# A change to a kernel

A Trainium2 kernel in Tile. Each change is traced through the code before it is run; then its result is given, and at the end why.

## The inputs

From the reference program:

~~~python
D_MODEL = 1024
BATCH = 1
SEQ = 1024
DEPTH = 1
MEM_LEN = 256
EPS = 1e-6
GLA_HEADS = 4
GLA_DK = 64
GLA_DV = 128
GLA_RANK = 16
GLA_TAU = 16.0
GLA_CHUNK = 64
SWA_HEADS = 8
SWA_KV_HEADS = 2
SWA_DH = 64
WINDOW = 128
REL_BUCKETS = 32
REL_MAX_DIST = 128
CROSS_HEADS = 4
CROSS_DH = D_MODEL // CROSS_HEADS
D_FF = 2816
CONV_WIDTH = 3
GLA_KW = GLA_HEADS * GLA_DK
GLA_VW = GLA_HEADS * GLA_DV
SWA_QW = SWA_HEADS * SWA_DH
SWA_KVW = SWA_KV_HEADS * SWA_DH
D_MIX = GLA_VW + SWA_QW
IN_SPLITS = (GLA_KW, GLA_KW, GLA_VW, GLA_VW, GLA_RANK, SWA_QW, SWA_KVW, SWA_KVW)
D_IN = 2320
kernel_name = "hybrid_gla_swa_parallel_heads"
_drawn_inputs = setup_inputs
def setup_inputs(seed: int = 0) -> dict:
    key = jax.random.key(seed)
    ks = jax.random.split(key, 24)
    f32 = jnp.float32
    def nrm(k, shape, scale):
        return jax.random.normal(k, shape, f32) * scale
    def gain(k, shape):
        return 1.0 + 0.02 * jax.random.normal(k, shape, f32)
    return {
        "x": nrm(ks[0], (BATCH, SEQ, D_MODEL), 1.0),
        "mem": nrm(ks[1], (BATCH, MEM_LEN, D_MODEL), 1.0),
        "norm_mix": gain(ks[2], (DEPTH, D_MODEL)),
        "w_in": nrm(ks[3], (DEPTH, D_MODEL, D_IN), D_MODEL ** -0.5),
        "w_alpha": nrm(ks[4], (DEPTH, GLA_RANK, GLA_KW), GLA_RANK ** -0.5),
        "b_alpha": nrm(ks[5], (DEPTH, GLA_KW), 0.1),
        "gla_gain": gain(ks[6], (DEPTH, GLA_DV)),
        "rel_bias": nrm(ks[7], (REL_BUCKETS, SWA_HEADS), 0.5),
        "sinks": nrm(ks[8], (DEPTH, SWA_HEADS), 0.5),
        "w_out": nrm(ks[9], (DEPTH, D_MIX, D_MODEL), D_MIX ** -0.5),
        "norm_cross": gain(ks[10], (DEPTH, D_MODEL)),
        "norm_mem": gain(ks[11], (DEPTH, D_MODEL)),
        "w_q_c": nrm(ks[12], (DEPTH, D_MODEL, D_MODEL), D_MODEL ** -0.5),
        "w_k_c": nrm(ks[13], (DEPTH, D_MODEL, D_MODEL), D_MODEL ** -0.5),
        "w_v_c": nrm(ks[14], (DEPTH, D_MODEL, D_MODEL), D_MODEL ** -0.5),
        "w_o_c": nrm(ks[15], (DEPTH, D_MODEL, D_MODEL), D_MODEL ** -0.5),
        "norm_ffn": gain(ks[16], (DEPTH, D_MODEL)),
        "w_up": nrm(ks[17], (DEPTH, D_MODEL, 2 * D_FF), D_MODEL ** -0.5),
        "conv_w": nrm(ks[18], (DEPTH, CONV_WIDTH, 2 * D_FF), CONV_WIDTH ** -0.5),
        "conv_b": nrm(ks[19], (DEPTH, 2 * D_FF), 0.01),
        "w_down": nrm(ks[20], (DEPTH, D_FF, D_MODEL), D_FF ** -0.5),
        "norm_final": gain(ks[21], (D_MODEL,)),
    }
def setup_inputs(seed=0):
    import zlib
    import numpy as np
    out = dict(_drawn_inputs(seed))
    spreads = {}
    factors = {'norm_mix': 3.032,
     'b_alpha': 2.792,
     'gla_gain': 6.208,
     'sinks': 28.939,
     'norm_cross': 8.0,
     'norm_mem': 8.0,
     'norm_ffn': 12.017,
     'conv_b': 24.029,
     'norm_final': 7.523}
    for name, (base, spread) in spreads.items():
        noise = np.random.default_rng([zlib.crc32(name.encode()), seed]).standard_normal(out[name].shape)
        drawn = base * np.exp(spread * noise) if base else spread * noise
        out[name] = __import__('jax').numpy.asarray(drawn.astype(out[name].dtype))
    for name, factor in factors.items():
        out[name] = (out[name] * factor).astype(out[name].dtype)
    return out
~~~

## The kernel

This version passes the check below. Parts that the changes do not touch are left out, as marked.

~~~python
import itertools
import math
from contextlib import ExitStack, contextmanager
import numpy as np
import concourse.bass as bass
import concourse.tile as tile
from concourse import mybir
from concourse.masks import make_identity
F32 = mybir.dt.float32
F32R = mybir.dt.float32r
BF16 = mybir.dt.bfloat16
I32 = mybir.dt.int32
AF = mybir.ActivationFunctionType
ALU = mybir.AluOpType
PSUM = bass.MemoryType.PSUM
DRAM = bass.MemoryType.DRAM
P = 128
T = 1024
D = 1024
NT = T // P
NK = D // P
MEM = 256
# ... lines 23 to 26 left out
NREL = 383
NW = 6
NPLAIN = 2
AHEAD = 2
# ... lines 31 to 44 left out
class Layer:
# ... lines 46 to 62 left out
    def stage(self, shape=(P, NK, P)):
        return self.wnew("st", shape, F32, 3)
# ... lines 65 to 73 left out
    def bank(self, role):
        return self.psum.tile([P, 512], F32, name=self.name("ps" + role), tag=role, bufs=self.roles[role])
    def split(self, src, hi, lo, gain=None):
        nc = self.nc
        if gain is None:
            h = nc.scalar.copy(out=hi, in_=src)
            l = nc.vector.tensor_tensor(out=lo, in0=src, in1=hi.bitcast(F32), op=ALU.subtract)
        else:
            h = nc.scalar.mul(out=hi, in_=src, mul=gain)
            l = nc.vector.scalar_tensor_tensor(out=lo, in0=src, scalar=gain, in1=hi.bitcast(F32),
                                               op0=ALU.mult, op1=ALU.subtract)
        return h, l
    def load(self, pieces, shape=(P, NK, P), alloc=None, parts=1, gains=None):
        st = self.fetch(pieces, shape)
        if gains is not None:
            self.nc.vector.tensor_tensor(out=st, in0=st, in1=gains.unsqueeze(2).to_broadcast(list(shape)),
                                         op=ALU.mult)
# ... lines 91 to 93 left out
        for c in range(0, shape[1], n):
            self.split(st[:, c:c + n], hi[:, c:c + n], lo[:, c:c + n])
        return hi, lo
    def fetch(self, pieces, shape=(P, NK, P)):
        st = self.stage(shape)
        for dst, src in pieces:
            self.fetched = self.nc.sync.dma_start(out=dst(st), in_=src)
        return st
    @staticmethod
    def columns(w, c0):
        return [(lambda t: t, w.rearrange("(kt p) c -> p kt c", p=P)[:, :, c0:c0 + P])]
    def load_cols(self, w, c0, gains=None):
        return self.load(self.columns(w, c0), gains=gains)
    def mm3(self, out, lh, ll, rh, rl, start, stop):
        mm = self.nc.tensor.matmul
        mm(out, lhsT=lh, rhs=rh, start=start, stop=False)
        mm(out, lhsT=lh, rhs=rl, start=False, stop=False)
        mm(out, lhsT=ll, rhs=rh, start=False, stop=stop)
    def proj_t(self, w, act, evac, order=range(NK), role="F"):
        hi, lo = w
        order = list(order)
        for h in range(2):
# ... lines 116 to 119 left out
            evac(slice(512 * h, 512 * h + 512), ps)
# ... lines 121 to 127 left out
    def rsqrt_steps(self, dst, ssq, n, width):
# ... lines 129 to 132 left out
        def guess():
            nc.vector.tensor_scalar(out=v, in0=ssq, scalar1=1.0 / n, scalar2=EPS, op0=ALU.mult, op1=ALU.add)
            nc.scalar.activation(out=t, in_=v, func=AF.Ln)
            nc.scalar.activation(out=y, in_=t, func=AF.Exp, scale=-0.5)
        def newton():
            nc.vector.tensor_tensor(out=t, in0=y, in1=y, op=ALU.mult)
            nc.vector.tensor_tensor(out=t, in0=t, in1=v, op=ALU.mult)
            nc.vector.tensor_scalar(out=t, in0=t, scalar1=-0.5, scalar2=1.5, op0=ALU.mult, op1=ALU.add)
            nc.vector.tensor_tensor(out=dst, in0=y, in1=t, op=ALU.mult)
        return guess, newton
    def sumsq(self, src, acc, n):
        junk = self.const.tile([P, T], BF16, name=self.name("junk"), tag="junk", bufs=1)
        self.nc.scalar.activation(out=junk[:, :n], in_=src, func=AF.Square, accum_out=acc)
    def broadcast_rows(self, cols, bc, halves=(0, 1), role="O"):
        nc = self.nc
        for h in halves:
            ps = self.bank(role)
            for i in range(4):
                nc.tensor.matmul(ps[:, i * P:(i + 1) * P], rhs=self.ident, start=True, stop=True,
                                 lhsT=cols[:, 4 * h + i:4 * h + i + 1].to_broadcast([P, P]))
            nc.scalar.copy(out=bc[:, 512 * h:512 * h + 512], in_=ps)
    def rstd_half(self, r, sq, half):
        ps = self.bank("O")
        for i in range(4 * half, 4 * half + 4):
            self.nc.tensor.matmul(ps[:, i:i + 1], lhsT=sq[:, i * P:(i + 1) * P], rhs=self.ones[:, 0:1],
                                  start=True, stop=True)
        sl = slice(4 * half, 4 * half + 4)
# ... lines 160 to 169 left out
    def act_set(self, s, after):
        with self.tc.issue_after(after.ins):
            self.nc.scalar.preload_act_table_set(s)
    def constants(self):
# ... lines 174 to 179 left out
        rows = [("norm_mix", a["norm_mix"], 8), ("norm_mem", a["norm_mem"], 8), ("norm_cross", a["norm_cross"], 8),
                ("norm_ffn", a["norm_ffn"], 8), ("gla_gain", a["gla_gain"], 1), ("conv_b", a["conv_b"], 44),
# ... lines 182 to 185 left out
        self.vec_at = 0
    def vectors(self, group, new, queue):
        nc, base = self.nc, self.vec_at
        v = new("vrows", [P, P], bufs=2)
        at = 0
        for nm, src, n in group:
            queue.dma_start(out=v[at:at + n, :], in_=src.rearrange("o (n p) -> (o n) p", p=P))
            self.col[nm] = base + at
            at += n
        ps = self.bank("O")
        nc.tensor.transpose(ps[:, :at], v[:at, :], self.ident[:at, :at])
        nc.vector.tensor_copy(out=self.vec[:, base:base + at], in_=ps[:, :at])
# ... lines 198 to 209 stand in the diff
        return self.vec[:, c:c + n]
    def v(self, nm, i=0):
        c = self.col[nm] + i
        return self.vec[:, c:c + 1]
    def swa_bias(self, new):
        nc, a = self.nc, self.a
        oh = new("prob", [BUCKETS + 1, NREL], bufs=4)
        nc.sync.dma_start(out=oh, in_=a["onehot"])
        rel = self.small("rel", [BUCKETS + 1, 8], bufs=1)
        nc.vector.memset(rel[BUCKETS:BUCKETS + 1], NEG)
        nc.sync.dma_start(out=rel[:BUCKETS], in_=a["rel_bias"])
        ps = self.bank("O")
# ... lines 222 to 227 left out
        for g in range(2):
            hs = slice(4 * g, 4 * g + 4)
            nc.sync.dma_start(out=skew[hs].rearrange("h (q i) -> h q i", i=NREL),
                              in_=line[hs].unsqueeze(1).to_broadcast([4, P, NREL]))
        src = skew[:, 127:127 + P * (NREL - 1)].rearrange("h (q i) -> q h i", i=NREL - 1)
        self.bias = [new("bias", [P, 4, 256], bufs=2) for _ in range(2)]
        for g in range(2):
            nc.sync.dma_start(out=self.bias[g], in_=src[:, 4 * g:4 * g + 4, 0:256])
# ... lines 236 to 245 left out
        nc.vector.tensor_scalar(out=self.nsink, in0=self.sink, scalar1=-1.0, scalar2=None, op0=ALU.mult)
# ... lines 247 to 263 left out
        parts = [[new("wg", [P, 3, MEM], F32R, 8) for _ in range(2)] for _ in range(3)]
# ... lines 265 to 275 left out
    def memory_parts(self, new):
# ... lines 277 to 281 left out
        weights, banks, keys = {}, [], []
        def room():
            return new("la", [P, 2, 512], F32R, 2)
        def save(t, src, ds, part):
            def high():
                nc.scalar.copy(out=t[:, 0], in_=src)
            def low():
                nc.vector.tensor_tensor(out=t[:, 1], in0=src, in1=t[:, 0].bitcast(F32), op=ALU.subtract)
                for q, d in enumerate(ds):
                    dst = d.rearrange("p (s x m) -> p s x m", s=2, x=2)[:, :, part]
                    nc.gpsimd.dma_start(out=dst, in_=t[:, :, q * MEM:(q + 1) * MEM].bitcast(F32))
            return high, low
        def prepare(n):
            if n < 8:
                c, k = 2 * (n // 4), 2 * (n % 4)
                shape, pieces = (P, 2, 512), [(lambda t: t, wv[:, k:k + 2, 256 * c:256 * c + 512])]
            else:
                shape, pieces = (P, NK, P), self.columns(a["w_k_c"][0], (n - 8) * P)
            st = self.fetch(pieces, shape)
            def high():
                weights[n] = self.wslot("wh", shape), self.wslot("wl", shape)
                nc.scalar.copy(out=weights[n][0], in_=st)
            def low():
                nc.vector.tensor_tensor(out=weights[n][1], in0=st, in1=weights[n][0].bitcast(F32), op=ALU.subtract)
            return high, low
        def multiply(n):
            wh, wl = weights.pop(n)
            if n < 8:
                c, k = 2 * (n // 4), 2 * (n % 4)
                if k == 0:
                    banks[:] = [self.bank("O") for _ in range(2)]
                for i in range(2):
                    tk = slice(i * P, (i + 1) * P)
                    for q in range(2):
                        self.mm3(banks[i], mh[k + q][:, tk], ml[k + q][:, tk], wh[:, q], wl[:, q], k + q == 0,
                                 k + q == NK - 1)
                if k < NK - 2:
                    return []
                (h0, l0), (h1, l1) = (save(room(), banks[i], (v_d[c], v_d[c + 1]), i) for i in range(2))
# ... lines 321 to 334 left out
    def load_row(self, i, keep, new):
        t = keep("gr", (P, T), bufs=4) if i < 4 else new("prob", (P, T), bufs=4)
        self.nc.sync.dma_start(out=t, in_=self.a["x"][0, i * P:(i + 1) * P, :])
        return t
    def save_x(self, new):
        self.xt_d = self.dram.tile([NK, P, T], F32, name="xt_d")
        for k, (hi, lo) in enumerate(self.x):
            for h in range(2):
                sl = slice(512 * h, 512 * h + 512)
# ... lines 344 to 346 left out
    def row_weights(self, cols, ks=range(NK), alloc=None):
# ... lines 348 to 351 left out
        for g in range(ks.start, ks.stop, step):
            m = min(step, ks.stop - g)
            pieces, at = [], 0
            for c0, c in cols:
                pieces.append((lambda t, at=at, c=c: t[:, :, at:at + c], w[:, g:g + m, c0:c0 + c]))
                at += c
# ... lines 358 to 361 left out
    def row_tile(self, i, weights, evac, role="F"):
        n, hs, ls = weights
        ps = self.bank(role)
        tk = slice(i * P, (i + 1) * P)
        for k, (xh, xl) in enumerate(self.x):
            self.mm3(ps[:, :n], xh[:, tk], xl[:, tk], hs[k], ls[k], k == 0, k == NK - 1)
        evac(i, ps)
    def rows_a(self, keep, new):
        nc = self.nc
        self.ga = keep("ga", [P, NT, 16])
        self.sv = new("sv", [P, NT, P])
        self.gva = keep("gva", [P, NT, P])
        def evac(i, ps):
            r = self.rstd[:, i:i + 1]
            nc.scalar.mul(out=self.ga[:, i], in_=ps[:, 0:16], mul=r)
            for d, c in ((self.sv, 16), (self.gva, 144)):
                nc.vector.tensor_scalar(out=d[:, i], in0=ps[:, c:c + P], scalar1=r, scalar2=None, op0=ALU.mult)
# ... lines 379 to 381 left out
        def load_weights(k0, k1):
            st, at = self.stage((P, k1 - k0, n)), 0
            for c0, c in cols:
                nc.sync.dma_start(out=st[:, :, at:at + c], in_=w[:, k0:k1, c0:c0 + c])
                at += c
            return st
        hs, ls = [None] * NK, [None] * NK
        def split_weights(st, k0, k1):
            hi, lo = (self.wslot("w", (P, k1 - k0, n)) for _ in range(2))
            for k in range(k0, k1):
                hs[k], ls[k] = hi[:, k - k0], lo[:, k - k0]
                self.split(st[:, k - k0], hs[k], ls[k], self.v("norm_mix", k))
        xr = [self.load_row(0, keep, new)]
        st = [load_weights(0, 3), load_weights(3, 6)]
        xr.append(self.load_row(1, keep, new))
        st.append(load_weights(6, 8))
        xr += [self.load_row(i, keep, new) for i in range(2, NT)]
# ... lines 399 to 404 left out
        def transposed(i, k):
            tk = slice(i * P, (i + 1) * P)
            ps = self.bank("S").rearrange("p (k t) -> p k t", k=4)
            for q in range(4):
                nc.tensor.transpose(ps[:, q], xr[i][:, (k + q) * P:(k + q + 1) * P], self.ident)
            self.split(ps, xh[:, k:k + 4, tk], xl[:, k:k + 4, tk])
# ... lines 411 to 414 left out
        def products(ps, i, ks):
            tk = slice(i * P, (i + 1) * P)
            for k in ks:
                self.mm3(ps[:, :n], xh[:, k, tk], xl[:, k, tk], hs[k], ls[k], k == 0, k == NK - 1)
        e = mybir.EngineType
        with self.tc.manual_schedule(engines={e.PE, e.DVE, e.Activation}):
            transposed(0, 0)
            split_weights(st[0], 0, 3)
            transposed(0, 4)
            for i in range(NT):
                ps = self.bank("FO"[i % 2])
                cuts = (0, 3, 6, NK) if i == 0 else (0, NK)
                for k0, k1 in zip(cuts, cuts[1:]):
                    if i == 0 and k0:
                        split_weights(st[k0 // 3], k0, k1)
# ... lines 430 to 440 left out
    def rows_b(self, new, weights, between):
        n, hs, ls = weights
        self.gvb = [new("gvb", [P, 2, 384], bufs=4) for _ in range(NT // 2)]
        def part(ps, i, ks):
            tk = slice(i * P, (i + 1) * P)
            for k in ks:
                xh, xl = self.x[k]
                self.mm3(ps[:, :n], xh[:, tk], xl[:, tk], hs[k], ls[k], k == 0, k == NK - 1)
        def evac(i, ps):
            self.nc.vector.tensor_scalar(out=self.gvb[i // 2][:, i % 2], in0=ps[:, :n],
                                         scalar1=self.rstd[:, i:i + 1], scalar2=None, op0=ALU.mult)
# ... lines 452 to 457 left out
        for i in range(3, NT):
            b = self.bank("F")
            part(b, i, range(NK))
            evac(i, b)
            next(between, None)
    def gla_v(self, i, h):
        return self.gva[:, i] if h == 0 else self.gvb[i // 2][:, i % 2, P * (h - 1):P * h]
    def gate_silu(self, after):
        with self.tc.issue_after(after.ins):
            for t in self.gr:
                last = self.nc.scalar.activation(out=t, in_=t, func=AF.Silu)
        self.act_set(EXP_LN, last)
    def cols_in(self, t, w, scale):
        for _ in self.cols_parts(t, w, scale):
            pass
        return t
    def cols_parts(self, t, w, scale):
        hi, lo = w
        for h in range(2):
            sl = slice(512 * h, 512 * h + 512)
            ps = self.bank("F")
# ... lines 479 to 481 left out
            self.nc.vector.scalar_tensor_tensor(out=t[:, sl], in0=ps, scalar=scale, in1=self.rstd_bc[:, sl],
                                                op0=ALU.mult, op1=ALU.mult)
            yield
    def cols_gla(self, keep):
        w = self.a["w_in"][0]
        self.gk, self.gq, self.gr = [], [], []
        first = [self.load_cols(w, 256, self.mix_gains(0, NK))]
        def parts():
            for tiles, tag, c0, n, scale in ((self.gk, "gk", 256, 2, 1.0), (self.gq, "gq", 0, 2, 0.125),
                                             (self.gr, "gr", 1024, 4, 1.0)):
                for t in range(n):
                    dst = keep(tag, bufs=n)
                    tiles.append(dst)
                    weights = first.pop(0) if first else None
                    if weights is None and tiles is self.gk:
                        with self.tc.issue_after(self.masked.ins):
                            weights = self.load_cols(w, c0 + P * t, self.mix_gains(0, NK))
                    elif weights is None:
                        weights = self.load_cols(w, c0 + P * t, self.mix_gains(0, NK))
                    yield from self.cols_parts(dst, weights, scale)
# ... lines 502 to 511 left out
    def gla_gates(self, keep, new):
# ... lines 513 to 520 left out
        nc.vector.tensor_tensor(out=wal[64:96], in0=wf[64:96], in1=wal[64:96].bitcast(F32), op=ALU.subtract)
# ... lines 522 to 526 left out
        nc.vector.tensor_tensor(out=gs[:, :, 32:48], in0=self.ga, in1=gs[:, :, 0:16].bitcast(F32), op=ALU.subtract)
        at = new("prob", [96, T], F32R, 4)
        halves = [slice(0, 512), slice(512, 1024)]
        for h in range(2):
            ps = self.bank("S")
            for i in range(4):
                nc.tensor.transpose(ps[:96, i * P:(i + 1) * P], gs[:, 4 * h + i].bitcast(F32), self.ident)
            nc.vector.tensor_copy(out=at[:, halves[h]], in_=ps[:96])
        self.la = [keep("gr", bufs=4) for _ in range(2)]
        self.b = [keep("gr", bufs=4) for _ in range(2)]
# ... lines 537 to 539 left out
        for t in range(2):
            e = new("prob", [P, T], bufs=4)
            for sl in halves:
                ps = self.bank("S")
                nc.tensor.matmul(ps, lhsT=wal[:, t * P:(t + 1) * P], rhs=at[:, sl], start=True, stop=True)
# ... lines 545 to 547 left out
                nc.vector.scalar_tensor_tensor(out=self.la[t][:, sl], in0=ps, scalar=0.0, in1=e[:, sl], op0=ALU.min,
                                               op1=ALU.subtract)
            nc.vector.tensor_tensor_scan(out=self.b[t], data0=run, data1=self.la[t], initial=0.0, op0=ALU.mult,
# ... lines 551 to 554 left out
    def gla_decay_keys(self, keep):
        nc = self.nc
        self.ke = keep("ke", [P, 4, 2, 256])
        for t in range(2):
            b, d = self.chunks(self.b[t]), self.la[t]
            nc.vector.tensor_tensor(out=self.chunks(d), in0=b[:, :, 63:64].to_broadcast([P, 16, 64]), in1=b,
                                    op=ALU.subtract)
            nc.scalar.activation(out=d, in_=d, func=AF.Exp, scale=1.0 / 16)
            nc.vector.tensor_tensor(out=d, in0=d, in1=self.gk[t], op=ALU.mult)
            en = self.ke[:, 2 * t:2 * t + 2].rearrange("p g i c -> p (g i c)")
            nc.scalar.activation(out=en, in_=self.b[t], func=AF.Exp, scale=-1.0 / 16)
            nc.vector.tensor_tensor(out=self.gk[t], in0=self.gk[t], in1=en, op=ALU.mult)
# ... lines 567 to 574 left out
    def gla_decay_queries(self, keep):
        nc = self.nc
        self.dec = keep("dec", [P, 2, 16])
        for t in range(2):
# ... lines 579 to 581 left out
            nc.vector.tensor_tensor(out=self.gq[t], in0=self.gq[t], in1=eb, op=ALU.mult)
    def swa_fill(self, keep):
        columns = self.cols_gla(keep)
        def parts():
            for n in range(16):
                if n == 4:
                    self.gla_decay_keys(keep)
                elif n in (6, 7):
                    for g in (2 * n - 12, 2 * n - 11):
                        self.gla_key_rows(g)
                elif n == 8:
                    self.gla_decay_queries(keep)
                next(columns)
                yield
        return parts()
    def gla(self, new, prepare, multiply):
        nc = self.nc
        mixes = self.swa_mix()
        high, low, out = {}, {}, {}
        def weights(*parts):
            for n in parts:
                high[n], low[n] = prepare(n)
                if 6 <= n < 14:
                    with self.tc.issue_after(self.fetched.ins):
                        next(mixes)
        def splits(*parts):
            weights(*parts)
            for n in parts:
                high[n]()
                low[n]()
        def parts(*which):
            for n in which:
                out[n] = multiply(n)
        def read(n):
            for f in out[n]:
# ... lines 617 to 634 stand in the diff
            states = self.gla_states(2, states[4], sums, new, newton)
# ... lines 636 to 643 stand in the diff
            parts(4, 5)
            weights(6)
            r, newton = self.gla_norm(po, new, high[6])
            states = self.gla_states(4, states[4], sums, new, newton)
            o = self.gla_scaled(po, r, new)
            low[6]()
# ... lines 650 to 659 stand in the diff
            weights(10)
            r, newton = self.gla_norm(po, new, high[10])
            states = self.gla_states(6, states[4], sums, new, newton)
            o = self.gla_scaled(po, r, new)
            low[10]()
            self.gla_mask(pa)
            read(8)
            read(9)
# ... lines 668 to 680 stand in the diff
            read(12)
            r, newton = self.gla_norm(po, new, high[15])
            low[15]()
            newton()
            read(13)
            o = self.gla_scaled(po, r, new)
            parts(15)
            read(14)
            read(15)
            gated = self.gla_gated(6, o, new)
            self.gla_split(6, gated)
        for u in range(2):
            for h in range(2):
# ... lines 694 to 696 left out
    def gla_state_sums(self, i):
        ps = [self.bank("S").rearrange("p (q t v) -> p q t v", q=2, t=2) for _ in range(2)]
        for q in range(2):
            for t in range(2):
                for c, p in ((0, 0), (1, 1), (0, 1), (1, 0)):
                    h = 2 * t + p
                    self.nc.tensor.matmul(ps[c][64 * p:64 * p + 64, q, t],
                                          lhsT=self.ke[64 * c:64 * c + 64, i // 2, q, 64 * h:64 * h + 64],
                                          rhs=self.gla_v(i + q, h)[64 * c:64 * c + 64], start=True, stop=True)
        return ps
    def gla_states(self, i, state, ps, new, between=None):
        nc = self.nc
        states = [state]
        for n in range(4):
            if n == 2 and between:
                between()
            nxt = new("S", [P, 2, P], bufs=5)
            for t in range(2):
                nc.vector.scalar_tensor_tensor(out=nxt[:, t], in0=state[:, t],
                                               scalar=self.dec[:, t, 2 * i + n:2 * i + n + 1],
                                               in1=ps[n % 2][:, n // 2, t], op0=ALU.mult, op1=ALU.add)
            state = nxt
            states.append(nxt)
# ... lines 720 to 755 stand in the diff
        for p in range(2):
            sq = new("lse", [P, 512], bufs=2).rearrange("p (n v) -> p n v", n=4)
            nc.scalar.activation(out=sq, in_=po[p], func=AF.Square)
            nc.vector.tensor_reduce(out=ssq[:, 4 * p:4 * p + 4], in_=sq, axis=mybir.AxisListType.X, op=ALU.add)
        if after:
            after()
        r = self.small("grs", [P, 8])
        guess, newton = self.rsqrt_steps(r, ssq, P, 8)
        guess()
        return r, newton
    def gla_scaled(self, po, r, new):
        o = [new("o", [P, 4, P], bufs=2) for _ in range(2)]
        for n in range(4):
            for p in range(2):
                self.scaled = self.nc.scalar.mul(out=o[p][:, n], in_=po[p][:, n], mul=r[:, 4 * p + n:4 * p + n + 1])
        return o
    def gla_gated(self, i, o, new):
        nc = self.nc
        tk = slice(i * P, (i + 2) * P)
        gated = []
        for u in range(2):
            pt = self.bank("S").rearrange("p (t q) -> p t q", t=2)
            for t in range(2):
# ... lines 779 to 787 stand in the diff
        sl = slice((i % 4) * P, (i % 4 + 2) * P)
        for u in range(2):
            hi, lo = self.og[u][i // 4]
            self.split(gated[u], hi[:, :, sl], lo[:, :, sl])
    def swa(self, new, fill):
        nc = self.nc
        self.ow_d = self.dram.tile([2, 2, 2, P, T], F32, name="ow_d")
        with self.tc.manual_schedule(engines={mybir.EngineType.PE}):
            probs, last = self.swa_softmax(0, new)
            for b in range(NT):
                done = probs
                if b < NT - 1:
                    probs, last = self.swa_softmax(b + 1, new)
                next(fill)
                pts = self.swa_transposed(b, done, new)
                next(fill)
                self.swa_values(b, pts, new)
        return last
# ... lines 806 to 809 left out
    def swa_softmax(self, b, new):
        nc = self.nc
        q = slice(b * P, (b + 1) * P)
        k0, nk = self.swa_keys(b)
        off = 256 - nk
        ps = [[self.bank("S").rearrange("p (t k) -> p t k", t=2) for _ in range(2)] for _ in range(2)]
        for u in range(2):
            for t in range(2):
                for g in range(2):
                    pr = slice(64 * g, 64 * g + 64)
                    nc.tensor.matmul(ps[u][g][:, t, :nk], lhsT=self.sq[2 * u + t][pr, q], rhs=self.sk[pr, k0:k0 + nk],
                                     start=True, stop=True)
        probs = []
        for u in range(2):
# ... lines 824 to 834 left out
            us = slice(4 * u, 4 * u + 4)
            nc.vector.scalar_tensor_tensor(out=nm, in0=mx, scalar=-1.0, in1=self.nsink[:, us], op0=ALU.mult,
                                           op1=ALU.min)
            den = self.small("den", [P, 4])
            for n in range(4):
                last = nc.scalar.activation(out=prob[:, n, :nk], in_=prob[:, n, :nk], func=AF.Exp,
# ... lines 841 to 843 left out
            last = nc.scalar.activation(out=es, in_=es, func=AF.Exp)
            nc.vector.tensor_tensor(out=den, in0=den, in1=es, op=ALU.add)
            nc.vector.reciprocal(out=den, in_=den)
            for n in range(4):
                nc.vector.tensor_scalar(out=prob[:, n, :nk], in0=prob[:, n, :nk], scalar1=den[:, n:n + 1],
                                        scalar2=None, op0=ALU.mult)
            probs.append(prob)
        return probs, last
    def swa_transposed(self, b, probs, new):
        nc = self.nc
        out = []
        for j in range(self.swa_keys(b)[1] // P):
            for g in range(2):
                pp = self.bank("S").rearrange("p (n q) -> p n q", n=4)
# ... lines 858 to 864 left out
    def swa_values(self, b, pts, new):
# ... lines 866 to 868 left out
        po = self.bank("O")
        for j in range(nb):
            for g in range(2):
                nc.tensor.matmul(po[64 * g:64 * g + 64], lhsT=self.sv[:, k0 // P + j, 64 * g:64 * g + 64],
                                 rhs=pts[2 * j + g], start=j == 0, stop=j == nb - 1)
        ow = [new("pts", [P, 512], F32R, 9) for _ in range(2)]
        self.split(po, *ow)
        for s, t in enumerate(ow):
            for u in range(2):
                dst = self.ow_d[s, u, b // 4].rearrange("p (t q) -> p t q", t=2)[:, :, (b % 4) * P:(b % 4 + 1) * P]
                src = t[:, 256 * u:256 * u + 256].bitcast(F32).rearrange("p (t q) -> p t q", t=2)
                nc.gpsimd.dma_start(out=dst, in_=src)
# ... lines 881 to 889 left out
    def mix_out(self, new, hcnew, o8):
        nc, a = self.nc, self.a
        tt = nc.vector.tensor_tensor
        sub, add = ALU.subtract, ALU.add
        t0, t1 = slice(0, 512), slice(512, 1024)
# ... lines 895 to 898 left out
        parts = {}
        ss = self.bc_tile("ss")
        def block(n, q, src):
# ... lines 902 to 904 left out
            self.split(src, hi, lo)
            self.qa.setdefault(n, []).append((hi, lo))
        for j in range(NK):
            c = slice(j * P, (j + 1) * P)
# ... lines 909 to 935 left out
            with self.tc.issue_after(self.turned.ins), self.tc.issue_after(self.scaled.ins):
# ... lines 937 to 946 left out
    def out_operands(self, new, hcnew):
        tt = self.nc.vector.tensor_tensor
        t0, t1 = slice(0, 512), slice(512, 1024)
# ... lines 950 to 957 left out
        def split(n, q, at, sl):
            hi, lo = pair(n, q)
            for i in range(2):
                self.split(self.oc[at + q + i][:, sl], hi[:, i], lo[:, i])
# ... lines 962 to 968 left out
        sub = ALU.subtract
# ... lines 970 to 1010 left out
    def query_sums(self, new):
        tiles = {n: [[new("sx", [P, 2, 512], F32R, 12) for _ in range(2)] for _ in range(2)] for n in ("s2", "s1", "s4")}
        for n, at, sl in (("s1", 4, slice(512, 1024)), ("s2", 0, slice(512, 1024)), ("s4", 4, slice(0, 512))):
# ... lines 1014 to 1020 left out
    def query_weights(self, h, new, b22=None):
# ... lines 1022 to 1028 left out
    def query_pair(self, weights, order, banks, tmp, o8, between=iter(())):
        nc, mm = self.nc, self.nc.tensor.matmul
# ... lines 1031 to 1037 left out
        ps, first = {}, order[1] == "4"
# ... lines 1039 to 1082 left out
    def scores(self, q, kt, g):
        ps = self.bank("S").rearrange("p (i k) -> p i k", i=2)
        for i in range(2):
            tk = slice((2 * g + i) * P, (2 * g + i + 1) * P)
# ... lines 1087 to 1089 left out
    def softmax(self, ps, g, cpnew):
# ... lines 1091 to 1094 left out
        pr = cpnew("cp", [P, 2, MEM], bufs=3)
# ... lines 1096 to 1103 left out
    def queries(self, new, tmp, cpnew, kvnew, o8):
        nc = self.nc
        q_d = self.dram.tile([2, 2, 2, P, T], F32, name="q_d")
        keep = lambda: kvnew("kt", [P, 2, 2, MEM], F32R)
        weights = self.query_weights(2, new, keep())
        sums = self.query_sums(new)
# ... lines 1110 to 1130 left out
    def cross(self, new, cpnew, o8, hcnew, q, q_d, probs, kt):
        nc, a = self.nc, self.a
        self.oc = []
        kts, vms, parts = {0: kt}, {}, {}
# ... lines 1135 to 1143 left out
        def transposed(h, g):
            if (h, g // 2) not in parts:
                parts[h, g // 2] = [new("pt", [P, 2, 512], F32R, 4) for _ in range(2)]
            pt = self.bank("TO"[g % 2]).rearrange("p (k q) -> p k q", k=2)
            pr = probs.pop((h, g))
# ... lines 1149 to 1198 left out
        first = self.out_first(plain, o8, lambda tag, shape, bufs: cpnew("cp", shape, bufs=3))
# ... lines 1200 to 1208 left out
        weights = self.out_weights(1, new)
# ... lines 1210 to 1213 left out
        for _ in early:
            pass
        for _ in middle():
# ... lines 1217 to 1247 left out
        for _ in range(2):
# ... lines 1249 to 1273 left out
    def out_pair(self, j, weights, h, tmp, role, order, between):
        nc = self.nc
        tt, mm = nc.vector.tensor_tensor, nc.tensor.matmul
# ... lines 1277 to 1280 left out
        at = dict(zip(order, (0, 1, 0, 2, 0, 2, 0) if j == 1 else (0, 1, 2, 0, 1, 2, 0)))
# ... lines 1282 to 1326 left out
    def cross_out(self, new, tmp, o8, weights, bc):
# ... lines 1328 to 1331 left out
        last = NK // 2 - 1
# ... lines 1333 to 1377 left out
        between = {0: lambda: self.rstd_half(rf, self.ss, 0), 1: lambda: next(g), 2: lambda: self.rstd_half(rf, self.ss, 1),
# ... lines 1379 to 1410 left out
        for to, t, of, u in ((x1, t1, x0, t1), (x0, t1, x0, t0), (x0, t0, x1, t1), (x1, t0, x0, t0)):
# ... lines 1412 to 1415 left out
        for n, half in which:
# ... lines 1417 to 1425 left out
    def up_plain(self, w, new, us=None):
# ... lines 1427 to 1440 left out
    def block_weights(self, w, cg, cv, wnew, halves, t14_first=False, by_dma=False):
        nc = self.nc
        tt = nc.vector.tensor_tensor
        src = w.rearrange("(kt p) c -> p kt c", p=P)
# ... lines 1445 to 1448 left out
        def parts(t, slot):
            hi, lo = slot(), slot()
            self.parted, _ = self.split(t, hi, lo)
            return [(hi[:, c:c + 4], lo[:, c:c + 4]) for c in range(0, t.shape[1], 4)]
# ... lines 1453 to 1536 left out
    def ffn_up(self, j, us, new):
# ... lines 1538 to 1540 left out
        last = nc.scalar.activation(out=yg, in_=yg, func=AF.Silu)
# ... lines 1542 to 1544 left out
    def down_loads(self, pre, hcnew):
# ... lines 1546 to 1551 left out
        def fetch(x, key, k, tile, count):
            x[key][k:k + count] = [tile[:, q] for q in range(count)]
            if x is a:
                src = self.g_d[n * key[1] + k:n * key[1] + k + count, :, 512 * key[0]:512 * key[0] + 512]
                src = src.rearrange("k p t -> p k t")
            else:
                src = self.a["w_down"][0, (n * key[0] + k) * P:(n * key[0] + k + count) * P,
# ... lines 1559 to 1573 left out
    def ffn_down(self, pre, hcnew):
        nc, n = self.nc, NJ // 2
        tt = nc.vector.tensor_tensor
        sub, add, mult = ALU.subtract, ALU.add, ALU.mult
# ... lines 1578 to 1586 left out
        def operand(src, new=None):
# ... lines 1588 to 1593 left out
        def product(ps, left, right, first, before=(), later=(), ops=(), tail=1, end=None):
            lows = {}
            def step(i, k, g, w):
                tk = slice(i * P, (i + 1) * P)
# ... lines 1598 to 1666 left out
        def finish(t, r, done, dc, todo, tc, queue=nc.gpsimd):
            def one():
# ... lines 1669 to 1710 left out
        def s1(k):
            mark = lows[max(k, AHEAD)]
# ... lines 1713 to 1727 left out
        before = [snapshot(x[i], c22[i], 4 + i, 1) for i in range(4)]
# ... lines 1729 to 1779 left out
    def run(self):
# ... lines 1781 to 1784 left out
        with xs:
            self.xnew = xs.enter_context(self.pool("xpool", "right"))
            with self.pool("keep") as keep:
                psums.enter_context(self.banks(F=2, S=4, O=2))
                self.constants()
                with self.pool("p1") as new:
# ... lines 1791 to 1800 left out
                    first = self.row_weights([(640, 384)], range(4))
# ... lines 1802 to 1819 left out
        with self.banks(F=3, S=3, T=1, O=1):
# ... lines 1821 to 1833 left out
            with self.pool("a", "right") as anew, self.pool("u", "right") as new, ExitStack() as wxs:
                with o8s:
                    with sqs:
# ... lines 1837 to 1839 left out
                        plain, first = self.plain_weights(1, hcnew), plain
# ... lines 1841 to 1890 left out
~~~

## The check

Each version is built for the chip and then run in the instruction-level simulator with its race detector on. The run must end, and the outputs must be finite and agree with the reference within bounds. A version can fail by a data race, a semaphore race, a deadlock, NaN or inf, wrong values, a read of memory that it has not written, or a refusal by the build. The simulator fills memory that was never written with NaN and refuses most reads of bytes that still belong to an earlier tile. Tile gives a tile its slot at its first write; tiles of one tag take their slots in the order in which the code first writes them, while other ready work may be reordered; a deadlock over slots is found when the kernel is built. The race detector takes semaphore waits and drains, with what follows from them, as order. Queue order serves between TensorE's matmuls and transposes, except in the row-tile case below; on another engine it does not order a compute instruction's write after an earlier compute instruction's read, whatever the distance. It also counts as data races, when nothing orders them, two engines on one PSUM bank and 32-partition quadrant, reads included; two matmuls from different row tiles of one tiling mode into one bank and quadrant; and two Pool instructions in which different Q7 cores both read or both write the same 16 partitions, the cores being counted from each operand's start partition. A wait on an engine's compute instruction covers its earlier compute instructions. Most reads of SBUF or PSUM bytes last written under another tensor's name are refused, padding included.

## Change 1, to the kernel above

~~~diff
--- before.py
+++ after.py
@@ -198,12 +198,13 @@
         self.vec_at += at
     def masks(self, keep):
         nc = self.nc
-        m = keep("mask", [P, P], F32)
-        self.mask_att = keep("mask_att", [P, P], I32)
+        m = keep("mask", [P, 64], F32)
+        self.mask_att = keep("mask_att", [P, 64], I32)
         nc.gpsimd.memset(m, 1.0)
-        nc.gpsimd.memset(m[0:64, 64:128], 0.0)
-        nc.gpsimd.affine_select(out=m, in_=m, pattern=[[1, P]], compare_op=ALU.is_ge, fill=0.0, base=0,
-                                channel_multiplier=-1)
+        for c in range(2):
+            half = m[64 * c:64 * c + 64]
+            nc.gpsimd.affine_select(out=half, in_=half, pattern=[[1, 64]], compare_op=ALU.is_ge, fill=0.0, base=0,
+                                    channel_multiplier=-1)
         nc.vector.tensor_copy(out=self.mask_att, in_=m)
     def mix_gains(self, k, n):
         c = self.col["norm_mix"] + k
@@ -617,18 +618,20 @@
                 f()
         self.og = [[tuple(self.xnew("x", [P, 2, 512], F32R, 16) for _ in range(2)) for _ in range(2)]
                    for _ in range(2)]
-        self.att2 = new("att", [P, 2, 4, P])
+        self.att2 = new("att", [P, 2, 4, 64])
         nc.gpsimd.memset(self.att2, 0.0)
         state = new("S", [P, 2, P], bufs=5)
         nc.gpsimd.memset(state, 0.0)
         with self.tc.manual_schedule(engines={mybir.EngineType.DVE, mybir.EngineType.Activation}):
             splits(0, 1, 2)
             sums, pa = self.gla_state_sums(0), self.gla_attention(0)
+            self.gla_mask(pa)
             states = self.gla_states(0, state, sums, new)
-            self.gla_mask(pa)
-            parts(0, 1)
+            parts(0)
+            po = self.gla_inside(0)
+            parts(1)
             splits(3, 4)
-            po = self.gla_products(0, states)
+            self.gla_across(0, po, states)
             sums, pa = self.gla_state_sums(2), self.gla_attention(2)
             parts(2, 3)
             r, newton = self.gla_norm(po, new)
@@ -636,8 +639,9 @@
             o = self.gla_scaled(po, r, new)
             self.gla_mask(pa)
             splits(5)
+            po = self.gla_inside(2)
             gated = self.gla_gated(0, o, new)
-            po = self.gla_products(2, states)
+            self.gla_across(2, po, states)
             sums, pa = self.gla_state_sums(4), self.gla_attention(4)
             read(3)
             self.gla_split(0, gated)
@@ -650,10 +654,12 @@
             self.gla_mask(pa)
             splits(7)
             gated = self.gla_gated(2, o, new)
-            parts(6, 7)
+            parts(6)
+            po = self.gla_inside(4)
+            parts(7)
             self.gla_split(2, gated)
             splits(8, 9)
-            po = self.gla_products(4, states)
+            self.gla_across(4, po, states)
             sums, pa = self.gla_state_sums(6), self.gla_attention(6)
             read(7)
             parts(8, 9)
@@ -668,13 +674,14 @@
             splits(11)
             gated = self.gla_gated(4, o, new)
             parts(10, 11)
+            po = self.gla_inside(6)
             splits(12)
             parts(12)
             read(10)
             self.gla_split(4, gated)
             splits(13)
             read(11)
-            po = self.gla_products(6, states)
+            self.gla_across(6, po, states)
             splits(14)
             parts(13, 14)
             weights(15)
@@ -720,36 +727,38 @@
         return states
     def gla_attention(self, i):
         nc = self.nc
-        pa = [self.bank("S").rearrange("p (n i) -> p n i", n=4) for _ in range(2)]
-        for q in range(2):
-            tk = slice((i + q) * P, (i + q + 1) * P)
-            for h in range(4):
-                t, p = h // 2, h % 2
-                pr = slice(64 * p, 64 * p + 64)
-                nc.tensor.matmul(pa[p][:, 2 * q + t], lhsT=self.gk[t][pr, tk], rhs=self.gq[t][pr, tk],
-                                 start=True, stop=True)
-        return pa
-    def gla_mask(self, pa):
-        mask = self.mask_att.unsqueeze(1).to_broadcast([P, 4, P])
-        for p in range(2):
-            self.nc.vector.copy_predicated(out=self.att2[:, p], mask=mask, data=pa[p])
-    def gla_products(self, i, states):
-        mm = self.nc.tensor.matmul
-        po = [self.bank("F").rearrange("p (n v) -> p n v", n=4) for _ in range(2)]
-        for q in range(2):
-            for t in range(2):
-                for p in range(2):
-                    first = q == t == 0
-                    mm(po[p][:, 2 * q + t], lhsT=self.att2[:, p, 2 * q + t], rhs=self.gla_v(i + q, 2 * t + p),
-                       start=first, stop=False, skip_group_check=not first)
+        pa = [self.bank("S")[:, :256].rearrange("p (n i) -> p n i", n=4) for _ in range(2)]
         for q in range(2):
             for t in range(2):
                 for c, p in ((0, 0), (1, 1), (0, 1), (1, 0)):
                     pr = slice(64 * p, 64 * p + 64)
                     c0 = (i + q) * P + 64 * c
-                    mm(po[p][64 * c:64 * c + 64, 2 * q + t], lhsT=self.gq[t][pr, c0:c0 + 64],
-                       rhs=states[2 * q + c][pr, t], start=False, stop=True, skip_group_check=q + t > 0)
+                    nc.tensor.matmul(pa[p][64 * c:64 * c + 64, 2 * q + t], lhsT=self.gk[t][pr, c0:c0 + 64],
+                                     rhs=self.gq[t][pr, c0:c0 + 64], start=True, stop=True)
+        return pa
+    def gla_mask(self, pa):
+        mask = self.mask_att.unsqueeze(1).to_broadcast([P, 4, 64])
+        for p in range(2):
+            self.nc.vector.copy_predicated(out=self.att2[:, p], mask=mask, data=pa[p])
+    def gla_inside(self, i):
+        po = [self.bank("F").rearrange("p (n v) -> p n v", n=4) for _ in range(2)]
+        for q in range(2):
+            for t in range(2):
+                for c, p in ((0, 0), (1, 1), (0, 1), (1, 0)):
+                    first, d, pr = q == t == 0, c ^ p, slice(64 * c, 64 * c + 64)
+                    self.nc.tensor.matmul(po[p][64 * d:64 * d + 64, 2 * q + t], lhsT=self.att2[pr, p, 2 * q + t],
+                                          rhs=self.gla_v(i + q, 2 * t + p)[pr], start=first, stop=False,
+                                          skip_group_check=not first)
         return po
+    def gla_across(self, i, po, states):
+        for q in range(2):
+            for t in range(2):
+                for c, p in ((0, 0), (1, 1), (0, 1), (1, 0)):
+                    pr = slice(64 * p, 64 * p + 64)
+                    c0, d = (i + q) * P + 64 * c, c ^ p
+                    self.nc.tensor.matmul(po[p][64 * d:64 * d + 64, 2 * q + t], lhsT=self.gq[t][pr, c0:c0 + 64],
+                                          rhs=states[2 * q + c][pr, t], start=False, stop=True,
+                                          skip_group_check=q + t > 0)
     def gla_norm(self, po, new, after=None):
         nc = self.nc
         ssq = self.small("gssq", [P, 8])
@@ -779,9 +788,14 @@
                 for q in range(2):
                     self.turned = nc.tensor.transpose(pt[:, t, q * P:(q + 1) * P], o[t][:, 2 * q + u], self.ident)
             g = new("eb", [P, 2, 2 * P], bufs=2)
-            for t in range(2):
-                nc.vector.scalar_tensor_tensor(out=g[:, t], in0=pt[:, t], scalar=self.v("gla_gain"),
-                                               in1=self.gr[2 * u + t][:, tk], op0=ALU.mult, op1=ALU.mult)
+            def gate(out, src, gr):
+                nc.vector.scalar_tensor_tensor(out=out, in0=src, scalar=self.v("gla_gain"), in1=gr, op0=ALU.mult,
+                                               op1=ALU.mult)
+            gate(g[:, 0], pt[:, 0], self.gr[2 * u][:, tk])
+            turned = [x.rearrange("p (q c i) -> p c q i", q=2, c=2)
+                      for x in (g[:, 1], pt[:, 1], self.gr[2 * u + 1][:, tk])]
+            for c in range(2):
+                gate(turned[0][:, c], turned[1][:, 1 - c], turned[2][:, c])
             gated.append(g)
         return gated
     def gla_split(self, i, gated):
~~~

### Trace

1. Hunks in order.
- `masks`: `mask` and `mask_att` shrink to [128, 64]. One Pool memset, then two Pool `affine_select`s on partitions 0-63 and 64-127.
- `gla`, start: `att2` becomes [P, 2, 4, 64]. `gla_mask` moves before `gla_states`; `gla_products` splits into `gla_inside` and `gla_across`, with `parts(1)` between.
- `gla`, later hunks: `gla_inside(2)`, `(4)`, `(6)` move ahead of `gla_gated(0)`, `parts(7)` and `parts(12)`.
- `gla_attention`: 64x64 products into columns 0-255 of two "S" banks.
- `gla_inside`/`gla_across`: K=64 products into two "F" banks, output half `d = c ^ p`.
- `gla_gated`: the t=1 gating is done per chunk with halves exchanged.

2. Mask contents. The old mask kept i >= j inside each 64-row chunk and zero across chunks. The new row 64c+j needs i >= j for i in 0..63. Each select has `base=0, channel_multiplier=-1` over a 64-partition operand, so the second half is right if its channel counts from the operand's start. The Trainium skill does not state the convention for this instruction. It describes flops as counted by channel from the start partition, and the check counts Q7 cores from each operand's start partition, which fits. If it were absolute, half 2 would be all zero and values would be wrong. The residual risk is small.

3. Pool cores on `m`. The memset writes partitions 64-79 with core 4; the second select writes them with core 0. Does something order them? The select reads and overwrites bytes the memset wrote, so there is a tracked RAW and WAW dependency, and Tile emits the completion wait that this case needs. The two selects touch disjoint partitions. The later `tensor_copy` is on DVE, behind both.

4. `gla_attention`. lhsT is `gk[t][64p.., c0:c0+64]`, rhs `gq` on the same rows, output `pa[p][64c:64c+64, 2q+t]`, [64, 64]. First trip q=t=0: (c,p)=(0,0) goes to bank pa[0], rows 0-63; (1,1) to pa[1], rows 64-127; (0,1) to pa[1], rows 0-63; (1,0) to pa[0], rows 64-127. The row tile is p and the bank is pa[p], so no bank receives two row tiles. Each is `start=True, stop=True`; a later start clears bits, not data. All 128 rows by 4x64 columns are written, which is exactly what `gla_mask` reads.

5. `att2`. Its memset covers the whole tile. `copy_predicated` has out, mask and data all [P, 4, 64], with one PSUM input. The sequence is mask, inside(0), mask, inside(2), mask, inside(4), mask, inside(6): every overwrite is traced after the preceding reader, so Tile holds the WAR. The unmasked entries stay zero.

6. Start flags of `gla_inside`. With q=t=0 the four (p,d) pairs are (0,0), (1,0), (1,1), (0,1), each once. So each bank half is cleared exactly once, by its first matmul. Later n=2q+t columns find clear bits and overwrite. `gla_across` then accumulates where bits are set: same p, same d, same n. Across uses `states[2*q+c]` and queries of chunk c, landing on the half d that inside filled from chunk c. The sums match.

7. Halves. po[1] holds chunk c in half 1-c. `gla_norm` and `gla_scaled` work per partition, so they are indifferent. The transpose puts the swapped halves in columns of pt[:, 1]. The view (q c i) -> c q i with `turned[1][:, 1 - c]` against `turned[2][:, c]` and out `[:, c]` restores token order. For q=1, c=0: out columns 128-191 come from pt columns 192-255, chunk 0. Correct. Shapes are all [P, 2, 64] with one PSUM operand.

8. Slots. "F" has two banks. inside(2) follows `gla_scaled` of the earlier po; inside(4) and inside(6) likewise. "S" has four: sums plus pa take four, pa is freed by the mask and sums by the states before the next pair. `gla_gated(0)` takes two after both were read. No slot cycle.

9. Row tiles inside `gla_inside`. Row tile is c, column half d. po[0] gets row tile 0 in half 0 and row tile 1 in half 1; po[1] the reverse. One bank with two row tiles, but different quadrants, so there is no conflict within the function.

10. Row tiles between inside and across. Across uses row tile p. po[0] half 1: inside row tile 1, across row tile 0. po[1] half 1: inside row tile 0, across row tile 1. Both are 64x64 tiles, same bank and quadrants. The old code used a K=128 product first, so this pairing is new. Queue order alone does not serve here, and the DVE wait for `states` does not cover inside, since the states precede inside in trace order. Is there another order?

11. What stands between on PE, in trace order: index 0, `parts(1)`; index 2, `gla_gated(0)`'s transposes; index 4, `parts(7)`; index 6, `parts(12)`. The products of `parts` have 128 contraction rows, and so do the transposes by `self.ident`. These occupy every row group, so each is in queue order with the inside matmul before it and with the across matmul after it. The Trainium skill states that matmuls start and complete in program order. That chain orders the pair.

12. Does that sequence survive scheduling? In the printed lines only DVE and Activation are under `manual_schedule`, so PE may go by priority and readiness. For index 0, `splits(0, 1, 2)` precedes the mask, so `parts(1)` is ready when inside(0) is. For index 4, `splits(7)` is traced after the mask but before inside(4). For index 2 the transposes wait for `o`, scaled on ACT before `splits(5)`, likely early. For index 6, `parts(12)` waits for `splits(12)`, traced after inside(6), while the states for 6 are finished earlier; across(6) could become ready first. In favour of the traced order: `parts(10, 11)` puts 48 matmuls on PE ahead of inside(6), time for those splits. The timing cannot be settled from the printed lines.

13. Forecast. Values, shapes, flags and slots come out right. The riskiest new access is `gla_across` writing po half 1 from the other row tile than `gla_inside`; the line that closes it is the full-array work between, `parts(1)`, the transposes, `parts(7)` and `parts(12)`. If the scheduler moves across(6) ahead of `parts(12)`, a data race would be the first failure. A pass is somewhat more likely.

Verdict before the run: it passes the check (chance of passing: 60 in 100).

### Result

The version failed with a data race.

~~~text
PsumBankConflict: PSUM bank conflict (core 0): PE WRITE(psF474_2729) and the earlier PE WRITE(psF474_2729) both use PSUM bank 6, partitions 64-95, and nothing orders them: the earlier instruction is PE instruction #1402 and engine PE is only synchronized with PE instructions through #1375. PSUM collision: two Tensor Engine matmuls from different row tiles (stationary operands at SBUF partitions 0 and 64, tiling mode 64x64) write the same PSUM bank quadrant (partitions 64-127 and 64-127) without ordering. The PE array runs different row tiles of one tiling mode concurrently; on trn2 this is NRT error 1004 (PSUM_COLLISION) at 4 or more fp32 columns per matmul and silently wrong sums at 1-2 columns.
Prior Instruction I-2744 :  PE Matmult out=[dt.float32@psF474_2729_set+33152:[[512, 64], [1, 128]]] in=[dt.float32@gvb422_2372_set+640:[[768, 64], [1, 128]], dt.float32@att452_2640_set+448:[[512, 64], [1, 64]]] start_tensor_calc=False stop_tensor_calc=False tile_size=(64, 64) tile_position=(0, 64) 
Current Instruction I-2772 :  PE Matmult out=[dt.float32@psF474_2729_set+32768:[[512, 64], [1, 128]]] in=[dt.float32@S453_2642_set+16384:[[256, 64], [1, 128]], dt.float32@gq238_1449_set+65536:[[1024, 64], [1, 64]]] start_tensor_calc=False stop_tensor_calc=True tile_size=(64, 64) tile_position=(64, 64) 
~~~

## Trying a fix

Step 10 found the pairing: PE #1402 (I-2744) is `gla_inside(0)` from row tile 0; I-2772 is `gla_across(0)` from row tile 64, both on `po[1]` partitions 64-127. Known order ends at #1375, so a repair must supply a semaphore path from `gla_inside` through DVE to every `gla_across` product.

~~~diff
--- before.py
+++ after.py
@@ -752,4 +752,8 @@
         return po
     def gla_across(self, i, po, states):
+        self.nc.vector.memset(self.att2[:, :, :, 0:1], 0.0)
+        for t in range(2):
+            heads = self.chunks(self.gq[t])[:, 2 * i:2 * i + 4, 0:1]
+            self.nc.vector.tensor_copy(out=heads, in_=heads)
         for q in range(2):
             for t in range(2):
~~~

The `memset` must wait for all 16 readers of `att2`. The copies follow it on DVE and rewrite one column of every `gq` slice that `gla_across` loads, so each product waits behind them. Values hold: the next `gla_mask` rewrites column 0's unmasked entries, and the copies are exact. The new risks are the left-out `chunks` helper and a wait cycle among DVE, PE and slots; neither looks likely, and no PSUM is added. Chance of passing: 80 in 100.

The patched version passed the check.

The pass confirms that the added semaphore order closes the reported fault and that no such race is left at the other three calls; the patched version was not run on a chip. The text before the patch says that a repair must go "through DVE" and reach "every `gla_across` product". That is too strict: any semaphore wait or drain would serve that orders the half 1 products of `gla_inside` before those of `gla_across`. The patch cures, keeping the 64-wide tiles. It also makes the half 0 products wait, which share a row tile and needed no wait. It relies on the left-out `chunks`. No other printed place needs mending.

## Why change 1 failed

The deciding rule is in the check and the message: between TensorE's matmuls and transposes queue order serves, except between matmuls from different row tiles of one tiling mode into one bank and quadrant. The kernel before the change was protected by its shapes: `gla_products` used a K=128 product first, and then only row tile p in `po[p]`, so no two row tiles of one tiling mode met in a bank and quadrant.

Chip harm is unclear (not run): the Trainium skill's PSUM page makes such an overlap an error, but its TensorE page says that matmuls complete in program order, and the scheduled place of `parts(1)` is not shown.

The trace in hindsight. Step 10 found the exact pair, "po[1] half 1: inside row tile 0, across row tile 1". Step 11 then closed it with "That chain orders the pair". It assumed that full-array matmuls between the two hand order on. The check takes semaphore waits and drains as order and excepts different row tiles of one tiling mode in one bank and quadrant from queue order; neither `parts(1)` nor the transposes were shown to put a wait on `gla_inside` before `gla_across`. Step 10's own remark on `states` had already removed the obvious wait.

Steps 12 and 13 made the fault depend on across(6) overtaking `parts(12)`; the message shows index 0. The patched version orders index 6 the same way as the others, since its added lines stand inside `gla_across`. Step 12's "48 matmuls" for `parts(10, 11)` cannot be counted, since the branch of `multiply` for n >= 8 is not printed. The pass bears out steps 4 to 7 on rows, flags and halves.

To carry over. When matmuls into PSUM run in row tiles, list the row tile and tiling mode of every write per bank and quadrant across all functions that write there. Where two row tiles of one tiling mode differ, look for a semaphore wait or a drain between them; full-array matmuls in between are not among what the check names as order.
